# A change to a kernel

A Trainium2 kernel in raw Bass. Each change is traced through the code before it is run; then its result is given, and at the end why.

## The inputs

From the reference program:

~~~python
D_MODEL = 1024
BATCH = 1
SEQ = 1024
DEPTH = 1
HEAD_DIM = 64
DSA_HEADS = 8
IDX_HEADS = 8
IDX_DIM = 64
TOPK_MAX = 256
SWA_HEADS = 8
SWA_KV_HEADS = 2
WINDOW = 128
BLOCK = 128
MEM_TOKENS = 256
MEM_HEADS = 4
MEM_HEAD_DIM = D_MODEL // MEM_HEADS
D_MIX = (DSA_HEADS + SWA_HEADS) * HEAD_DIM
D_FF = 4 * D_MODEL
ROPE_THETA = 10000.0
LN_EPS = 1e-5
DEEPNORM_ALPHA = (2.0 * DEPTH) ** 0.25
DEEPNORM_BETA = (8.0 * DEPTH) ** -0.25
IN_SIZES = (DSA_HEADS * HEAD_DIM, HEAD_DIM, HEAD_DIM,
            IDX_HEADS * IDX_DIM, IDX_DIM, IDX_HEADS,
            SWA_HEADS * HEAD_DIM, SWA_KV_HEADS * HEAD_DIM, SWA_KV_HEADS * HEAD_DIM)
IN_COLS = sum(IN_SIZES)
kernel_name = "hymba_dsa_swa_sink_deepnorm_layer"
_drawn_inputs = setup_inputs
def setup_inputs(seed: int = 0) -> dict:
    key = jax.random.key(seed)
    ks = jax.random.split(key, 20)
    f32 = jnp.float32
    n = lambda k, shape, s: jax.random.normal(k, shape, f32) * s
    x = n(ks[0], (BATCH, SEQ, D_MODEL), 1.0)
    mem = n(ks[1], (BATCH, MEM_TOKENS, D_MODEL), 1.0)
    positions = jnp.broadcast_to(jnp.arange(SEQ, dtype=jnp.int32)[None, :], (BATCH, SEQ))
    return {
        "x": x,
        "mem": mem,
        "positions": positions,
        "w_in": n(ks[2], (DEPTH, D_MODEL, IN_COLS), D_MODEL ** -0.5),
        "b_in": n(ks[3], (DEPTH, IN_COLS), 0.01),
        "swa_sinks": n(ks[4], (DEPTH, SWA_HEADS), 0.5),
        "w_o": n(ks[5], (DEPTH, D_MIX, D_MODEL), D_MIX ** -0.5 * DEEPNORM_BETA),
        "ln1_g": 1.0 + n(ks[6], (DEPTH, D_MODEL), 0.02),
        "ln1_b": n(ks[7], (DEPTH, D_MODEL), 0.02),
        "wq_mem": n(ks[8], (DEPTH, D_MODEL, D_MODEL), D_MODEL ** -0.5),
        "wk_mem": n(ks[9], (DEPTH, D_MODEL, D_MODEL), D_MODEL ** -0.5),
        "wv_mem": n(ks[10], (DEPTH, D_MODEL, D_MODEL), D_MODEL ** -0.5),
        "wo_mem": n(ks[11], (DEPTH, D_MODEL, D_MODEL), D_MODEL ** -0.5 * DEEPNORM_BETA),
        "ln2_g": 1.0 + n(ks[12], (DEPTH, D_MODEL), 0.02),
        "ln2_b": n(ks[13], (DEPTH, D_MODEL), 0.02),
        "w_up": n(ks[14], (DEPTH, D_MODEL, D_FF), D_MODEL ** -0.5 * DEEPNORM_BETA),
        "w_down": n(ks[15], (DEPTH, D_FF, D_MODEL), D_FF ** -0.5 * DEEPNORM_BETA),
        "ln3_g": 1.0 + n(ks[16], (DEPTH, D_MODEL), 0.02),
        "ln3_b": n(ks[17], (DEPTH, D_MODEL), 0.02),
    }
def setup_inputs(seed=0):
    import zlib
    import numpy as np
    out = dict(_drawn_inputs(seed))
    spreads = {}
    factors = {'b_in': 8.0,
     'swa_sinks': 8.0,
     'ln1_g': 2.723,
     'ln1_b': 2.851,
     'ln2_g': 7.972,
     'ln2_b': 7.419,
     'ln3_g': 8.168,
     'ln3_b': 8.213}
    for name, (base, spread) in spreads.items():
        noise = np.random.default_rng([zlib.crc32(name.encode()), seed]).standard_normal(out[name].shape)
        drawn = base * np.exp(spread * noise) if base else spread * noise
        out[name] = __import__('jax').numpy.asarray(drawn.astype(out[name].dtype))
    for name, factor in factors.items():
        out[name] = (out[name] * factor).astype(out[name].dtype)
    return out
~~~

## The kernel

This version passes the check below. Parts that the changes do not touch are left out, as marked.

~~~python
import numpy as np
import concourse.bass as bass
from concourse import mybir
from concourse.alu_op_type import AluOpType as ALU
from contextlib import ExitStack
F32 = mybir.dt.float32
F32R = mybir.dt.float32r
I32 = mybir.dt.int32
U8 = mybir.dt.uint8
U16 = mybir.dt.uint16
BF16 = mybir.dt.bfloat16
ACT = mybir.ActivationFunctionType
AX = mybir.AxisListType
P = 128
SEQ = 1024
D = 1024
FF = 4096
HEAD = 64
HEADS = 8
MEM = 256
MEM_HEADS = 4
MEM_HEAD = D // MEM_HEADS
TOPK = 256
NT = SEQ // P
NK = D // P
HALF = 512
ALPHA = 2.0 ** 0.25
LN_EPS = 1e-5
SCALE = HEAD ** -0.5
# ... lines 30 to 32 left out
FIRST_TOPK_TILE = TOPK // P
V_COLS = HEADS + HEAD + 2 * HEAD
CHUNK = 2048
PIECES = 4
C_V, C_K, C_IQ, C_SQ, C_DQ = 0, 1, 2, 4, 6
C_MEM = 8
C_MIX = C_MEM + 4 * MEM_HEADS
# ... lines 40 to 50 left out
def rope_units():
    units = [(C_K, ("k", 0), hf) for hf in range(2)]
# ... lines 53 to 56 left out
ROPE = rope_units()
N_HALVES = 2 * len(ROPE)
N_ROPE_INDEX = 2 + 4
N_ROPE_SWA = N_ROPE_INDEX + 4
INDEX_HALF = 2 * N_ROPE_INDEX + 3
BESIDE_HALF = INDEX_HALF + (NT - FIRST_TOPK_TILE)
WIDE_HALF = BESIDE_HALF + 1
ROT = HEAD // 2
BIAS_COLUMN = {("k", 0): 0}
for _m in range(2):
    BIAS_COLUMN[("iq", _m)] = 2 + 2 * _m
    BIAS_COLUMN[("dq", _m)] = 6 + 2 * _m
# ... lines 69 to 112 stand in the diff
        last[c] = ("A", A_ROPE + 2 * r + 1)
    for h in range(MEM_HEADS):
        for what, use in enumerate((0, 1, 5, 9)):
            last[C_MEM + 4 * h + what] = ("A", A_MEM + 10 * h + use)
    for n in range(12):
# ... lines 118 to 128 left out
def build_layer(nc, a):
    def place(name, shape, dtype, kb):
        return nc.alloc_sbuf_tensor_at(name, shape, dtype, offset=base + int(kb * 1024))
    base = (nc.sbuf_base + 63) // 64 * 64
    ctx = ExitStack()
    with ctx:
        def sem(name):
            return ctx.enter_context(nc.semaphore(name))
# ... lines 137 to 141 left out
        w_lo = [place(f"w_lo{s}", [P, CHUNK], F32R, w_at[s] + 8) for s in range(4)]
        x_hi = place("x_hi", [P, NK, SEQ], F32R, 48)
        x_lo = place("x_lo", [P, NK, SEQ], F32R, 80)
        h_buf = place("h_buf", [P, NT, D], F32, 48)
        mem_hi = place("mem_hi", [P, NK, MEM], F32R, 80)
# ... lines 147 to 152 stand in the diff
        roped = [[place(f"roped{s}_{h}", [P, HALF], F32, (156, 191)[s] + 2 * h) for h in range(2)]
                 for s in range(2)]
        score, at = {}, 160.0
        for i in range(FIRST_TOPK_TILE, NT):
            score[i] = place(f"score{i}", [P, (i + 1) * P], F32, at)
# ... lines 158 to 164 left out
        b_v = place("b_v", [P, V_COLS], F32, 120)
        act_hi = place("act_hi", [P, NT, NK, P], F32R, 112)
        act_lo = place("act_lo", [P, NT, NK, P], F32R, 144)
        v_all = place("v_all", [P, NT, V_COLS], F32, 176.5)
        cos = place("cos", [P, SEQ], F32, 183)
# ... lines 170 to 181 stand in the diff
        minus_rank = place("minus_rank", [P, N_SEL], F32, 204.09375)
        sign = place("sign", [P, N_SEL], F32, 204.125)
        trial = place("trial", [P, N_SEL], I32, 204.15625)
        plain = place("plain", [P, N_SEL], I32, 204.1875)
        refused = place("refused", [P, N_SEL], I32, 204.21875)
        negative = place("negative", [P, N_SEL], F32, 204.25)
        threshold = place("threshold", [P, N_SEL], F32, 204.28125)
# ... lines 189 to 195 stand in the diff
        p_store = place("p_store", [P, NT, HALF], F32, 176.5)
        gamma = place("gamma", [P, D], F32, 192.5)
        beta = place("beta", [P, D], F32, 196.5)
        x_res = [place(f"x_res{s}", [P, HALF], F32, 200.5 + 2 * s) for s in range(2)]
        p_work = [place(f"p_work{s}", [P, HALF], F32, 200.5 + 2 * s) for s in range(2)]
# ... lines 201 to 203 left out
        ident = place("ident", [P, P], F32, 204.5)
        swa_mask = place("swa_mask", [P, 2 * P], F32, 205.5)
        causal = place("causal", [P, 2 * P], F32, 206.5)
        bias_qk = place("bias_qk", [P, 14], F32, 207.5)
        sinks = place("sinks", [P, HEADS], F32, 207.5625)
        neg_sinks = place("neg_sinks", [P, HEADS], F32, 207.59375)
# ... lines 210 to 224 left out
        banks = ctx.enter_context(nc.psum_tensor("banks", [P, 8 * HALF], F32))
        ring_a = [banks[:, s * HALF:(s + 1) * HALF] for s in range(2)]
        ring_l = [banks[:, (1 + s) * 2 * HALF:(2 + s) * 2 * HALF] for s in range(2)]
        ring_t = [banks[:, (6 + s) * HALF:(7 + s) * HALF] for s in range(2)]
# ... lines 229 to 231 left out
        i_full, i_free = sems("i_full", 3), sems("i_free", 3)
        l_full, l_free = sems("l_full", 2), sems("l_free", 2)
        t_full, t_free = sems("t_full", 2), sems("t_free", 2)
        a_full, a_free = sems("a_full", 2), sems("a_free", 2)
        def freed(eng, sem2, n):
            if n >= 2:
                eng.wait_ge(sem2[n % 2], n // 2)
        def filled(eng, sem2, n):
            eng.wait_ge(sem2[n % 2], n // 2 + 1)
        def emptied(eng, sem2, n):
            eng.wait_ge(sem2[n % 2], n // 2 + 1)
        def chunk_used(eng, c):
            if c == C_V:
                eng.wait_ge(v_full, NT)
# ... lines 246 to 257 stand in the diff
            if tile < NT:
# ... lines 259 to 269 stand in the diff
        q_split = sem("q_split")
        qk_stored = sems("qk_stored", 2)
        keys_in = sem("keys_in")
        q_in = sems("q_in", 3)
# ... lines 274 to 290 left out
        dve_step = sem("dve_step")
        kv_hi_done = sem("kv_hi_done")
        stored = sems("stored", 2)
        prob_done = sem("prob_done")
# ... lines 295 to 301 stand in the diff
        hi_done = sem("hi_done")
        x_res_in = sems("x_res_in", 2)
        gb_in = sem("gb_in")
        bn_done = sem("bn_done")
# ... lines 306 to 314 left out
        g_dram = nc.dram_tensor("g_dram", [NK, P, D], F32, kind="Internal").ap()
# ... lines 316 to 343 left out
        def _(sp):
            def load_gb(n):
                sp.dma_start(gamma[:], a["gamma"][n].partition_broadcast(P)).then_inc(gb_in, 16)
                sp.dma_start(beta[:], a["beta"][n].partition_broadcast(P)).then_inc(gb_in, 16)
            def load_queries(j):
                if j < NT - FIRST_TOPK_TILE:
# ... lines 350 to 366 stand in the diff
                        for m in range(2):
                            r0 = row + (2 * m + half) * P
                            sp.dma_start(q_tile[j % 3][d0:d0 + ROT, 4 * m:4 * m + 4, :].bitcast(F32),
                                         qk_dram[part, r0:r0 + P, i * P:(i + 1) * P]
# ... lines 371 to 377 stand in the diff
                for j in range(4):
                    for part, key in enumerate((key_hi[j], key_lo[j])):
                        for d0 in range(0, P, ROT):
                            r0 = d0 % HEAD // ROT * P + j * ROT
                            sp.dma_start(key[d0:d0 + ROT, :].bitcast(F32),
                                         qk_dram[part, r0:r0 + ROT, :]).then_inc(keys_in, 16)
            sp.dma_start(raw[0][:, 0:columns_of(0)], source_of(0)).then_inc(raw_in[0], 16)
            for k in range(4):
                sp.dma_start(x_raw[k][:], a["x_t"][k]).then_inc(x_in[k], 16)
            sp.dma_start(pos_i[:], a["positions"].partition_broadcast(P)).then_inc(pos_in, 16)
            sp.dma_start(inv_freq[:], a["inv_freq"]).then_inc(pos_in, 16)
            for k in range(4, 6):
                sp.dma_start(x_raw[k][:], a["x_t"][k]).then_inc(x_in[k], 16)
            sp.dma_start(raw[1][:], source_of(1)).then_inc(raw_in[1], 16)
            for k in range(6, NK):
                sp.dma_start(x_raw[k][:], a["x_t"][k]).then_inc(x_in[k], 16)
            sp.dma_start(b_v[:], a["bias_v"].partition_broadcast(P)).then_inc(consts_in, 16)
            sp.dma_start(sinks[:], a["sinks"].partition_broadcast(P)).then_inc(consts_in, 16)
            for name, tile in CONSTS:
                sp.dma_start(tile[:], a[name]).then_inc(consts_in, 16)
            att_loaded = 3
            for c in range(2, N_CHUNKS):
# ... lines 400 to 406 left out
                if c == C_MEM:
                    for j in range(3):
                        load_queries(NT - FIRST_TOPK_TILE + j)
                if c == C_MEM + 2:
# ... lines 411 to 417 stand in the diff
                if c == C_MIX + 2:
                    chunk_used(sp, C_MIX - 1)
                    for s in range(2):
                        sp.wait_ge(stored[s], 16 * 4 * MEM_HEADS)
                    attended(sp, 2 * NT - 1)
                    load_gb(0)
                if c == C_U + 1:
                    sp.wait_ge(ln_done, NT)
                    load_gb(1)
                if c == C_MLP + 2:
                    sp.wait_ge(ln_done, 2 * NT)
                    load_gb(2)
                if c == 2:
                    sp.wait_ge(v_w_ready, PIECES)
                else:
                    sp.wait_ge(w_ready, PIECES * (c - 2))
                dst = raw[c % 2][:, 0:columns_of(c)]
                if C_G <= c < C_MLP:
                    dst = dst.rearrange("p (k n) -> p k n", k=4)
                sp.dma_start(dst, source_of(c)).then_inc(raw_in[c % 2], 16)
            for t in range(NT):
                sp.wait_ge(ln_done, 2 * NT + t + 1)
                sp.dma_start(a["out"][t], h_buf[:, t, :]).then_inc(out_done, 16)
            sp.wait_ge(out_done, 16 * NT)
        @block.gpsimd
        def _(pool):
# ... lines 444 to 462 left out
        def _(pe):
# ... lines 464 to 504 left out
            def split_scores(dst, q, key, k0, width):
                for lo in range(0, width, HALF):
                    hi = min(lo + HALF, width)
                    pe.matmul(dst[:, lo:hi], q, key_hi[key][:, k0 + lo:k0 + hi], start=True, stop=False)
                    mm = pe.matmul(dst[:, lo:hi], q, key_lo[key][:, k0 + lo:k0 + hi], start=False, stop=True)
                return mm
# ... lines 511 to 521 left out
            def memory_product(use):
                h, what = divmod(use, 10)
                n = A_MEM + 10 * h
                m = n + what
                if use == 0:
                    pe.wait_ge(mem_lo_done, 1)
                pe.wait_ge(w_ready, PIECES * (C_MEM + 4 * h + (what if what < 2 else 2 + (what - 2) // 4)))
                freed(pe, a_free, m)
                dst = ring_a[m % 2]
                if what < 2:
                    wh, wl = parts_of(C_MEM + 4 * h + what, NK)
                    for j in range(2):
                        col = slice(j * P, (j + 1) * P)
                        mm = exact(dst[:, j * MEM:(j + 1) * MEM],
                                   [(wh[:, k, col], wl[:, k, col], mem_hi[:, k, :], mem_lo[:, k, :])
                                    for k in range(NK)])
                elif what < 6:
                    emptied(pe, a_free, n)
                    wh, wl = parts_of(C_MEM + 4 * h + 2, 2)
                    for j in range(2):
                        col = slice((2 * (what - 2) + j) * P, (2 * (what - 2) + j + 1) * P)
                        mm = exact(dst[:, j * MEM:(j + 1) * MEM],
                                   [(wh[:, k, col], wl[:, k, col], kv_hi[0][:, k, :], kv_lo[0][:, k, :])
                                    for k in range(2)])
                else:
                    emptied(pe, a_free, n + 1)
                    wh, wl = parts_of(C_MEM + 4 * h + 3, 2)
                    mt, half = divmod(what - 6, 2)
                    row = slice(mt * P, (mt + 1) * P)
                    col = slice(half * HALF, (half + 1) * HALF)
# ... lines 552 to 601 stand in the diff
                    for j in range(4):
                        mm = pe.transpose(ring_t[(n + g) % 2][:, j * P:(j + 1) * P],
                                          block_of(4 * g + j), ident[:])
                    mm.then_inc(t_full[(n + g) % 2], 1)
# ... lines 606 to 622 left out
            def product(g):
# ... lines 624 to 629 left out
                for kh in range(2):
                    wh, wl = parts_of(c + kh, 4)
                    mm = exact(ring_l[n % 2][:, 0:HALF],
                               [(act_hi[:, t, 4 * kh + k, :], act_lo[:, t, 4 * kh + k, :],
                                 wh[:, k, :], wl[:, k, :]) for k in range(4)],
                               first=(kh == 0), final=(kh == 1))
                mm.then_inc(l_full[n % 2], 1)
            def up(u):
# ... lines 638 to 643 left out
                for j in range(2):
                    n = A_UP + 2 * u + j
                    freed(pe, a_free, n)
                    col = slice(j * P, (j + 1) * P)
                    tiles = slice(4 * hf, 4 * hf + 4)
                    exact(ring_a[n % 2][:], [(wh[:, k, col], wl[:, k, col],
                                              act_hi[:, tiles, k, :], act_lo[:, tiles, k, :])
                                             for k in range(NK)]).then_inc(a_full[n % 2], 1)
            def down(u):
# ... lines 653 to 656 left out
                for tt in range(4):
# ... lines 658 to 660 left out
                    for half in range(2):
                        col = slice(half * HALF, (half + 1) * HALF)
                        mm = exact(ring_l[n % 2][:, col],
                                   [(hid_hi[u % 2][:, j, tok], hid_lo[u % 2][:, j, tok],
# ... lines 665 to 679 stand in the diff
                product(g)
                if g + 2 < NT:
                    turn_o(g + 2)
                if transposed_at(g):
# ... lines 684 to 692 left out
        def _(act):
            act.wait_ge(raw_in[0], 16)
            for p in range(PIECES):
                col = v_piece(p)
                act.activation(w_hi[0][:, col], raw[0][:, col], ACT.Copy).then_inc(v_w_rounded, 1)
            for k in range(NK):
                act.wait_ge(x_in[k], 16)
                act.activation(x_hi[:, k, :], x_raw[k][:], ACT.Copy).then_inc(x_hi_done, 1)
# ... lines 701 to 763 left out
            def round_mem():
                act.wait_ge(mem_in, 16)
                act.activation(mem_hi[:], mem_raw[:], ACT.Copy).then_inc(mem_hi_done, 1)
                for s in range(2):
                    act.wait_ge(qk_stored[s], 32 * len(ROPE))
            def move_memory(use):
                h, what = divmod(use, 10)
                m = A_MEM + use
                filled(act, a_full, m)
                if what < 2:
                    if h:
                        filled(act, a_full, m - 10 + 4)
                    act.activation(kv_hi[what][:], ring_a[m % 2][:], ACT.Copy).then_inc(kv_hi_done, 1)
                    return
                e = 8 * h + what - 2
                if e >= 2:
                    act.wait_ge(stored[e % 2], 16 * (e // 2))
                act.activation(stage_out[e % 2][:], ring_a[m % 2][:], ACT.Copy).then_inc(a_free[m % 2], 1)
                emptied(act, a_free, m)
                if what < 6:
                    k = 2 * (what - 2)
                    dst = g_dram[k:k + 2, :, h * MEM:(h + 1) * MEM].rearrange("k p n -> p k n")
                    src = stage_out[e % 2][:].rearrange("p (k n) -> p k n", k=2)
                else:
                    mt, half = divmod(what - 6, 2)
# ... lines 789 to 826 stand in the diff
                    count_wide(wide_bit_counted(n), unread_wide)
            def round_groups(n, t):
                for g in range(2):
                    filled(act, t_full, n + g)
# ... lines 831 to 847 left out
            for g in range(N_GEMM):
                stage, ch, t = g // (2 * NT), g // NT % 2, g % NT
                if stage == 1:
                    dst = p_store[:, t, :] if ch == 0 else p_work[t % 2][:]
# ... lines 852 to 855 left out
                    for hh in range(2):
                        col = slice(hh * MEM, (hh + 1) * MEM)
# ... lines 858 to 896 left out
        def _(dve):
# ... lines 898 to 1134 left out
            def set_wide(k):
                wide = slice(WIDE, N_SEL)
                at = {}
                def weigh():
                    dve.wait_ge(wide_counted, (TOP_BIT - k + 1) * (N_SEL - WIDE))
                    at["level"] = then(dve.tensor_tensor(level[:, wide], count[:, wide], offset[:, wide],
                                                         ALU.add))
                def find():
                    dve.wait_ge(dve_step, at["level"])
                    at["found"] = then(dve.tensor_scalar(refused[:, wide], level[:, wide], 0.0,
                                                         float(1 << k), ALU.is_lt, ALU.mult))
                def apply():
                    dve.wait_ge(dve_step, at["found"])
                    set_next(wide, k).then_inc(trial_ready, 1)
                    if k == 0:
                        wide_set[0] = True
                return [weigh, find, apply]
# ... lines 1152 to 1154 left out
            def select_for(us):
                while us > 0 and len(selected) < NT:
                    cost, tile = next(selection, (1e9, None))
                    us -= cost
                    if tile is not None:
                        selected.add(tile)
                    if pending:
                        pending.pop(0)()
# ... lines 1163 to 1165 left out
            def select_until(i):
                while i not in selected:
                    tile = next(selection)[1]
                    if tile is not None:
                        selected.add(tile)
# ... lines 1171 to 1176 left out
            def split_mem():
# ... lines 1178 to 1180 left out
                for s in range(2):
                    dve.wait_ge(qk_stored[s], 32 * len(ROPE))
                dve.wait_ge(dve_step, steps[0])
                place_now[0] = 1
            def split_memory(use):
                h, kv = divmod(use, 10)
                if kv < 2:
                    m = A_MEM + use
# ... lines 1189 to 1226 stand in the diff
                    dve.wait_ge(sink_done, tile + 1)
                    chain(dve.tensor_tensor(total, total, sink_exp[:], ALU.add))
                chain(dve.reciprocal(inv_sum[:], total))
                attended(dve, tile)
                col = HEADS * HEAD if tile < NT else 0
                dve.tensor_tensor(h_buf[:, tile % NT, col:col + HEADS * HEAD]
                                  .rearrange("p (h d) -> p h d", h=HEADS),
# ... lines 1234 to 1255 stand in the diff
                    dve.wait_ge(hi_done, count + g + 1)
                    dve.tensor_tensor(act_lo[:, t, 4 * g:4 * g + 4, :], ring_t[(n + g) % 2][:],
                                      act_hi[:, t, 4 * g:4 * g + 4, :].bitcast(F32), ALU.subtract)\
                        .then_inc(t_free[(n + g) % 2], 1)
# ... lines 1260 to 1282 left out
            def mem_probs(g):
                ch, t = divmod(g - 2 * NT, NT)
                dst = p_store[:, t, :] if ch == 0 else p_work[t % 2][:]
# ... lines 1286 to 1386 left out
    at = np.cumsum([0, HEADS * HEAD, HEAD, HEAD, HEADS * HEAD, HEAD, HEADS, HEADS * HEAD, 2 * HEAD, 2 * HEAD])
    w, b = w_in[0], b_in[0]
    names = ("dq", "dk", "dv", "iq", "ik", "iw", "sq", "sk", "sv")
    part = {n: (w[:, at[i]:at[i + 1]], b[at[i]:at[i + 1]]) for i, n in enumerate(names)}
# ... lines 1391 to 1434 left out
~~~

## The check

Each version is built for the chip and then run in the instruction-level simulator with its race detector on. The run must end, and the outputs must be finite and agree with the reference within bounds. A version can fail by a data race, a semaphore race, a deadlock, NaN or inf, wrong values, a read of memory that it has not written, or a refusal by the build. The simulator fills memory that was never written with NaN and refuses most reads of bytes that still belong to an earlier tile. The race detector takes semaphore waits and drains, with what follows from them, as order. Queue order serves between TensorE's matmuls and transposes, except in the row-tile case below; on another engine it does not order a compute instruction's write after an earlier compute instruction's read, whatever the distance. It also counts as data races, when nothing orders them, two engines on one PSUM bank and 32-partition quadrant, reads included; two matmuls from different row tiles of one tiling mode into one bank and quadrant; and two Pool instructions in which different Q7 cores both read or both write the same 16 partitions, the cores being counted from each operand's start partition. A wait on an engine's compute instruction covers its earlier compute instructions. Most reads of SBUF or PSUM bytes last written under another tensor's name are refused, padding included.

## Change 1, to the kernel above

~~~diff
--- before.py
+++ after.py
@@ -69,44 +69,56 @@
     BIAS_COLUMN[("sq", _m)] = 10 + 2 * _m
 HEAD_ROW = {"keys": 0, "iq": 2 * P, "D": 6 * P, "S": 10 * P}
 IDX = [(i, h) for i in range(FIRST_TOPK_TILE, NT) for h in range(HEADS)]
-ATT = [("S", i, h) for i in range(NT) for h in range(HEADS)]
-ATT += [("D", i, h) for i in range(NT) for h in range(HEADS)]
-def keys_of(unit):
-    kind, i, _ = unit
-    if kind == "D":
-        return 0, i + 1
+PAIR = 2
+SWA = [(i, h) for i in range(NT) for h in range(0, HEADS, PAIR)]
+NS = len(SWA)
+PAIRS = HEADS // PAIR
+DSA = [(i, h) for i in range(NT) for h in range(HEADS)]
+ND = len(DSA)
+BAND = 2 * P
+def band_of(i):
     return (i - 1, 2) if i else (0, 1)
+def tile_at(n):
+    return n // PAIRS if n < NS else NT + (n - NS) // HEADS
 A_ROPE = 0
 A_MEM = A_ROPE + N_HALVES
 A_ATT = A_MEM + 10 * MEM_HEADS
 A_UP = A_ATT + NT
 L_ATT = 0
-L_GEMM = L_ATT + len(ATT)
+L_GEMM = L_ATT + ND
 L_DOWN = L_GEMM + 3 * 2 * NT
-T_ATT = []
-_n = 0
-for _u in ATT:
-    T_ATT.append(_n)
-    _n += (keys_of(_u)[1] + 3) // 4
+T_SWA = 0
+T_DSA = []
+_n = T_SWA + NS
+for _i, _h in DSA:
+    T_DSA.append(_n)
+    _n += (_i + 4) // 4
 T_O = _n
 T_STAGE = T_O + 2 * NT
 N_SEL = NT - FIRST_TOPK_TILE
-WIDE = N_SEL - 2
+WIDE = N_SEL - 3
 TOP_BIT = 30
 SIGN_BIT = -(1 << 31)
 def wide_bit_beside_rope(v):
     return TOP_BIT - (v - WIDE_HALF) if WIDE_HALF <= v < N_HALVES else None
 def wide_bit_counted(n):
-    bit = TOP_BIT - (N_HALVES - WIDE_HALF) - n // 3
-    return bit if n >= 0 and n % 3 == 0 and bit >= 0 else None
-MEM_UNIT = 4
-def mem_step(n):
-    first, count = 8, 10 * MEM_HEADS
-    spread = NT * HEADS - first
-    for use in range(count):
-        if first + use * spread // count == n:
-            return use
-    return None
+    done = N_HALVES - WIDE_HALF
+    j = 2 * (n + 1) // 3
+    return TOP_BIT - done - j if n >= 0 and 3 * j // 2 == n and j <= TOP_BIT - done else None
+MEM_STEP = 2
+BUDGET_SWA = 1.5
+FIRST_PRODUCT = 3
+def product_steps():
+    cost = [48, 48] + 4 * [12] + 4 * [12]
+    total, at, steps = MEM_HEADS * sum(cost), 0, {}
+    for use in range(10 * MEM_HEADS):
+        n = FIRST_PRODUCT + (NS - FIRST_PRODUCT) * at // total
+        steps.setdefault(n, []).append(use)
+        at += cost[use % 10]
+    return steps
+PRODUCTS = product_steps()
+def products_at(n):
+    return PRODUCTS.get(n, [])
 def last_uses():
     last = {}
     for r, (c, _, _) in enumerate(ROPE):
@@ -147,6 +159,8 @@
         mem_lo = place("mem_lo", [P, NK, MEM], F32R, 88)
         logit = [place(f"logit{s}", [P, SEQ], F32, 96 + 4 * s) for s in range(2)]
         prob_t = [place(f"prob_t{s}", [P, SEQ], F32, 104 + 4 * s) for s in range(2)]
+        band_logit = [place(f"band_logit{s}", [P, PAIR * BAND], F32, 96 + 2 * s) for s in range(4)]
+        band_prob_t = [place(f"band_prob_t{s}", [P, PAIR * BAND], F32, 104 + 2 * s) for s in range(4)]
         key_hi = [place(f"key_hi{j}", [P, SEQ], F32R, 112 + 8 * j) for j in range(4)]
         key_lo = [place(f"key_lo{j}", [P, SEQ], F32R, 116 + 8 * j) for j in range(4)]
         q_tile = [place(f"q_tile{s}", [P, HEADS, P], F32R, 144 + 4 * s) for s in range(3)]
@@ -170,12 +184,13 @@
         sin = place("sin", [P, SEQ], F32, 187)
         rot_part = place("rot_part", [P, HALF], F32, 195)
         prob = [place(f"prob{s}", [P, SEQ], F32, 183 + 4 * s) for s in range(2)]
+        band_prob = [place(f"band_prob{s}", [P, PAIR * BAND], F32, 183 + 2 * s) for s in range(4)]
         kv_hi = [place(f"kv_hi{s}", [P, 2, MEM], F32R, 191 + 4 * s) for s in range(2)]
         kv_lo = [place(f"kv_lo{s}", [P, 2, MEM], F32R, 193 + 4 * s) for s in range(2)]
         stage_out = [place(f"stage_out{s}", [P, HALF], F32, 199 + 2 * s) for s in range(2)]
         q_hi = [place(f"q_hi{s}", [P, HALF], F32R, 199 + 2 * s) for s in range(2)]
-        neg_max = place("neg_max", [P, len(ATT)], F32, 203)
-        sums = place("sums", [P, len(ATT)], F32, 203.5)
+        neg_max = place("neg_max", [P, 2 * NT * HEADS], F32, 203)
+        sums = place("sums", [P, 2 * NT * HEADS], F32, 203.5)
         sink_exp = place("sink_exp", [P, HEADS], F32, 204)
         inv_sum = place("inv_sum", [P, HEADS], F32, 204.03125)
         count = place("count", [P, N_SEL], F32, 204.0625)
@@ -189,7 +204,7 @@
         ties = place("ties", [P, N_SEL], F32, 204.3125)
         level = place("level", [P, N_SEL], F32, 204.34375)
         offset = place("offset", [P, N_SEL], F32, 204.375)
-        unread_wide = [place(f"unread_wide{s}", [P, SEQ], BF16, 97 + 4 * s) for s in range(2)]
+        unread_wide = [place(f"unread_wide{s}", [P, SEQ], BF16, 60 + 4 * s) for s in range(3)]
         unread = [[place(f"unread{e}_{s}", [P, SEQ], U8, (197, 156)[e] + s) for s in range(2)] for e in range(2)]
         is_tie = unread[1][0]
         tie_rank = place("tie_rank", [P, SEQ], U16, 158)
@@ -246,12 +261,13 @@
                 return
             ring, n = LAST_USE[c]
             filled(eng, a_full if ring == "A" else l_full, n)
-        swa_out = [ring_l[s][:, HALF:] for s in range(2)]
+        ring_s = [banks[:, (2 + s) * HALF:(3 + s) * HALF] for s in range(3)]
+        swa_out = banks[:, 5 * HALF:6 * HALF]
         def indexed(eng, sem3, n):
             eng.wait_ge(sem3[n % 3], n // 3 + 1)
         def attended(eng, tile):
             if tile < NT:
-                eng.wait_ge(swa_full, tile + 1)
+                eng.wait_ge(swa_multiplied, PAIRS * (tile + 1))
             else:
                 filled(eng, a_full, A_ATT + tile - NT)
         def normalised(eng, tile):
@@ -259,11 +275,11 @@
                 eng.wait_ge(swa_free, tile + 1)
             else:
                 emptied(eng, a_free, A_ATT + tile - NT)
-        def multiplied(eng, n):
-            if n % HEADS == HEADS - 1:
-                attended(eng, n // HEADS)
+        def multiplied(eng, d):
+            if d % HEADS == HEADS - 1:
+                attended(eng, NT + d // HEADS)
             else:
-                eng.wait_ge(pv_done, n // HEADS * (HEADS - 1) + n % HEADS + 1)
+                eng.wait_ge(pv_done, d // HEADS * (HEADS - 1) + d % HEADS + 1)
         v_full = sem("v_full")
         v_done = sem("v_done")
         q_rounded = sem("q_rounded")
@@ -295,7 +311,9 @@
         pv_done = sem("pv_done")
         trial_ready = sem("trial_ready")
         wide_counted = sem("wide_counted")
-        swa_full = sem("swa_full")
+        swa_scored = sem("swa_scored")
+        swa_masked = sem("swa_masked")
+        swa_multiplied = sem("swa_multiplied")
         swa_free = sem("swa_free")
         sink_sum = sem("sink_sum")
         sink_done = sem("sink_done")
@@ -350,17 +368,19 @@
                     row, i = HEAD_ROW["iq"], FIRST_TOPK_TILE + j
                     units = N_ROPE_INDEX
                 else:
-                    kind, i, _ = ATT[(j - (NT - FIRST_TOPK_TILE)) * HEADS]
-                    row = HEAD_ROW[kind]
-                    units = N_ROPE_SWA if kind == "S" else len(ROPE)
+                    swa, i = j < NT - FIRST_TOPK_TILE + NT, (j - (NT - FIRST_TOPK_TILE)) % NT
+                    row = HEAD_ROW["S" if swa else "D"]
+                    units = N_ROPE_SWA if swa else len(ROPE)
                 for s in range(2):
                     sp.wait_ge(qk_stored[s], 64 * (units // 2))
                 if j >= 3:
-                    last = (j - 2) * HEADS - 1
-                    if last < len(IDX):
-                        indexed(sp, i_full, last)
+                    before = j - 3 - (NT - FIRST_TOPK_TILE)
+                    if before < 0:
+                        indexed(sp, i_full, (j - 2) * HEADS - 1)
+                    elif before < NT:
+                        sp.wait_ge(swa_scored, PAIRS * (before + 1))
                     else:
-                        filled(sp, l_full, L_ATT + last - len(IDX))
+                        filled(sp, l_full, L_ATT + (before - NT) * HEADS + HEADS - 1)
                 for part in range(2):
                     for half in range(2):
                         d0 = part * HEAD + half * ROT
@@ -371,7 +391,7 @@
                                          .rearrange("(h d) t -> d h t", d=ROT)).then_inc(q_in[j % 3], 16)
             def mem_unit(c):
                 use = 10 * ((c - C_MEM) // 4) + (0, 1, 5, 9)[(c - C_MEM) % 4]
-                return next(n for n in range(NT * HEADS) if mem_step(n) == use)
+                return next(n for n in range(NS) if use in products_at(n))
             def load_keys():
                 for s in range(2):
                     sp.wait_ge(qk_stored[s], 64)
@@ -411,7 +431,7 @@
                     chunk_used(sp, C_MEM - 1)
                     sp.dma_start(mem_raw[:], a["mem_t"]).then_inc(mem_in, 16)
                 if C_MEM + 2 < c <= C_MIX + 2:
-                    ahead = 2 * NT if c == C_MIX + 2 else 3 + (mem_unit(c - 3) - 1) // HEADS
+                    ahead = 2 * NT if c == C_MIX + 2 else 3 + tile_at(mem_unit(c - 3) - 1)
                     while att_loaded < ahead:
                         load_queries(NT - FIRST_TOPK_TILE + att_loaded)
                         att_loaded += 1
@@ -552,50 +572,75 @@
                     mm = exact(dst[:], [(kv_hi[1][:, k, row], kv_lo[1][:, k, row], wh[:, k, col], wl[:, k, col])
                                         for k in range(2)])
                 mm.then_inc(a_full[m % 2], 1)
-            def scores(n):
-                kind, i, h = ATT[n]
-                k0, nk = keys_of(ATT[n])
-                key = 0 if kind == "D" else 2 + h // (HEADS // 2)
-                j = NT - FIRST_TOPK_TILE + n // HEADS
+            def swa_scores(g):
+                i, h = SWA[g]
+                k0, nk = band_of(i)
+                j = NT - FIRST_TOPK_TILE + i
                 pe.wait_ge(q_in[j % 3], 128 * (j // 3 + 1))
-                m = L_ATT + n
+                if g == 0:
+                    pe.wait_ge(wide_counted, (N_HALVES - WIDE_HALF) * (N_SEL - WIDE))
+                if g >= 3:
+                    pe.wait_ge(swa_masked, g - 2)
+                for e in range(PAIR):
+                    mm = split_scores(ring_s[g % 3][:, e * BAND:(e + 1) * BAND], q_tile[j % 3][:, h + e, :],
+                                      2 + h // (HEADS // 2), k0 * P, nk * P)
+                mm.then_inc(swa_scored, 1)
+            def swa_turn(g):
+                nk = band_of(SWA[g][0])[1]
+                pe.wait_ge(prob_done, g + 1)
+                m = T_SWA + g
+                freed(pe, t_free, m)
+                for b in range(PAIR * nk):
+                    e, j = divmod(b, nk)
+                    mm = pe.transpose(ring_t[m % 2][:, b * P:(b + 1) * P],
+                                      band_prob[g % 4][:, e * BAND + j * P:e * BAND + (j + 1) * P], ident[:])
+                mm.then_inc(t_full[m % 2], 1)
+            def swa_values(g):
+                i, h = SWA[g]
+                k0, nk = band_of(i)
+                if h == 0 and i:
+                    normalised(pe, i - 1)
+                emptied(pe, t_free, T_SWA + g)
+                v0 = HEADS + HEAD + HEAD * (h // (HEADS // 2))
+                for b in range(PAIR * nk):
+                    e, j = divmod(b, nk)
+                    mm = pe.matmul(swa_out[:, (h + e) * HEAD:(h + e + 1) * HEAD],
+                                   band_prob_t[g % 4][:, b * P:(b + 1) * P],
+                                   v_all[:, k0 + j, v0:v0 + HEAD], start=(j == 0), stop=(j == nk - 1))
+                mm.then_inc(swa_multiplied, 1)
+            def scores(d):
+                i, h = DSA[d]
+                nk = i + 1
+                j = NT - FIRST_TOPK_TILE + NT + i
+                pe.wait_ge(q_in[j % 3], 128 * (j // 3 + 1))
+                m = L_ATT + d
                 freed(pe, l_free, m)
-                if n == 0:
-                    pe.wait_ge(wide_counted, (N_HALVES - WIDE_HALF) * (N_SEL - WIDE))
+                if d == 0:
+                    pe.wait_ge(swa_masked, NS)
                 if nk * P > HALF:
                     normalised(pe, NT - 1)
-                split_scores(ring_l[m % 2], q_tile[j % 3][:, h, :], key, k0 * P, nk * P)\
-                    .then_inc(l_full[m % 2], 1)
-            def turn_probs(n):
-                nk = keys_of(ATT[n])[1]
-                pe.wait_ge(prob_done, n + 1)
+                split_scores(ring_l[m % 2], q_tile[j % 3][:, h, :], 0, 0, nk * P).then_inc(l_full[m % 2], 1)
+            def turn_probs(d):
+                nk = DSA[d][0] + 1
+                pe.wait_ge(prob_done, NS + d + 1)
                 for g in range((nk + 3) // 4):
-                    m = T_ATT[n] + g
+                    m = T_DSA[d] + g
                     freed(pe, t_free, m)
                     for j in range(4 * g, min(4 * g + 4, nk)):
                         mm = pe.transpose(ring_t[m % 2][:, (j % 4) * P:(j % 4 + 1) * P],
-                                          prob[n % 2][:, j * P:(j + 1) * P], ident[:])
+                                          prob[d % 2][:, j * P:(j + 1) * P], ident[:])
                     mm.then_inc(t_full[m % 2], 1)
-            def times_values(n):
-                kind, i, h = ATT[n]
-                k0, nk = keys_of(ATT[n])
-                if kind == "S":
-                    dst, done = swa_out[i % 2], swa_full
-                    if h == 0 and i >= 2:
-                        normalised(pe, i - 2)
-                else:
-                    m = A_ATT + i
-                    dst, done = ring_a[m % 2], a_full[m % 2]
-                    if h == 0:
-                        freed(pe, a_free, m)
-                for g in range((nk + 3) // 4):
-                    emptied(pe, t_free, T_ATT[n] + g)
-                v0 = HEADS if kind == "D" else HEADS + HEAD + HEAD * (h // (HEADS // 2))
-                for j in range(nk):
-                    mm = pe.matmul(dst[:, h * HEAD:(h + 1) * HEAD],
-                                   prob_t[n % 2][:, j * P:(j + 1) * P],
-                                   v_all[:, k0 + j, v0:v0 + HEAD], start=(j == 0), stop=(j == nk - 1))
-                mm.then_inc(done if h == HEADS - 1 else pv_done, 1)
+            def times_values(d):
+                i, h = DSA[d]
+                m = A_ATT + i
+                if h == 0:
+                    freed(pe, a_free, m)
+                for g in range((i + 4) // 4):
+                    emptied(pe, t_free, T_DSA[d] + g)
+                for j in range(i + 1):
+                    mm = pe.matmul(ring_a[m % 2][:, h * HEAD:(h + 1) * HEAD], prob_t[d % 2][:, j * P:(j + 1) * P],
+                                   v_all[:, j, HEADS:HEADS + HEAD], start=(j == 0), stop=(j == i))
+                mm.then_inc(a_full[m % 2] if h == HEADS - 1 else pv_done, 1)
             def turn_tile(n, block_of):
                 for g in range(2):
                     freed(pe, t_free, n + g)
@@ -665,15 +710,26 @@
                                      wh[:, j, col], wl[:, j, col]) for j in range(2)])
                     mm.then_inc(l_full[n % 2], 1)
             project_pairs(0, len(ROPE))
-            for n in range(len(ATT) + 3):
-                if n < len(ATT):
-                    scores(n)
-                if 0 <= n - 2 < len(ATT):
-                    turn_probs(n - 2)
-                if 0 <= n - 3 < len(ATT):
-                    times_values(n - 3)
-                if mem_step(n) is not None:
-                    memory_product(mem_step(n))
+            for n in range(NS + ND + 3):
+                if n < NS:
+                    swa_scores(n)
+                elif n < NS + ND:
+                    scores(n - NS)
+                uses = products_at(n)
+                for use in uses[0:1]:
+                    memory_product(use)
+                if 0 <= n - 3 < NS:
+                    swa_turn(n - 3)
+                if 0 <= n - 2 - NS < ND:
+                    turn_probs(n - 2 - NS)
+                for use in uses[1:2]:
+                    memory_product(use)
+                if 0 <= n - 4 < NS:
+                    swa_values(n - 4)
+                if 0 <= n - 3 - NS:
+                    times_values(n - 3 - NS)
+                for use in uses[2:]:
+                    memory_product(use)
             turn_o(0)
             turn_o(1)
             for g in range(N_GEMM):
@@ -789,38 +845,72 @@
                     dst = u_dram[2 * h + mt, :, half * HALF:(half + 1) * HALF]
                     src = stage_out[e % 2][:]
                 act.dma_start(dst, src).then_inc(stored[e % 2], 16)
-            def exp_unit(n):
-                width = keys_of(ATT[n])[1] * P
-                emptied(act, l_free, L_ATT + n)
-                if n >= 2:
-                    filled(act, t_full, T_ATT[n - 1] - 1)
-                act.activation(prob[n % 2][:, 0:width], logit[n % 2][:, 0:width], ACT.Exp, scale=-1.0,
-                               bias=neg_max[:, n:n + 1], accum_out=sums[:, n:n + 1]).then_inc(prob_done, 1)
-            def move_probs(n):
-                nk = keys_of(ATT[n])[1]
-                if n >= 2:
-                    multiplied(act, n - 2)
+            def swa_exp(g):
+                i, h = SWA[g]
+                width = band_of(i)[1] * P
+                act.wait_ge(swa_masked, g + 1)
+                if g >= 4:
+                    filled(act, t_full, T_SWA + g - 4)
+                for e in range(PAIR):
+                    col = slice(i * HEADS + h + e, i * HEADS + h + e + 1)
+                    ex = act.activation(band_prob[g % 4][:, e * BAND:e * BAND + width],
+                                        band_logit[g % 4][:, e * BAND:e * BAND + width], ACT.Exp, scale=-1.0,
+                                        bias=neg_max[:, col], accum_out=sums[:, col])
+                ex.then_inc(prob_done, 1)
+            def swa_move(g):
+                if g >= 4:
+                    act.wait_ge(swa_multiplied, g - 3)
+                m = T_SWA + g
+                filled(act, t_full, m)
+                w = PAIR * band_of(SWA[g][0])[1] * P
+                act.activation(band_prob_t[g % 4][:, 0:w], ring_t[m % 2][:, 0:w], ACT.Copy)\
+                    .then_inc(t_free[m % 2], 1)
+            def exp_unit(d):
+                i, h = DSA[d]
+                width = (i + 1) * P
+                col = slice((NT + i) * HEADS + h, (NT + i) * HEADS + h + 1)
+                emptied(act, l_free, L_ATT + d)
+                if d >= 2:
+                    filled(act, t_full, T_DSA[d - 1] - 1)
+                else:
+                    for g in (NS - 4 + 2 * d, NS - 3 + 2 * d):
+                        filled(act, t_full, T_SWA + g)
+                act.activation(prob[d % 2][:, 0:width], logit[d % 2][:, 0:width], ACT.Exp, scale=-1.0,
+                               bias=neg_max[:, col], accum_out=sums[:, col]).then_inc(prob_done, 1)
+            def move_probs(d):
+                nk = DSA[d][0] + 1
+                if d >= 2:
+                    multiplied(act, d - 2)
+                else:
+                    act.wait_ge(swa_multiplied, NS - 2 + 2 * d)
                 for g in range((nk + 3) // 4):
-                    m = T_ATT[n] + g
+                    m = T_DSA[d] + g
                     filled(act, t_full, m)
                     w = min(4, nk - 4 * g) * P
-                    act.activation(prob_t[n % 2][:, g * HALF:g * HALF + w], ring_t[m % 2][:, 0:w],
+                    act.activation(prob_t[d % 2][:, g * HALF:g * HALF + w], ring_t[m % 2][:, 0:w],
                                    ACT.Copy).then_inc(t_free[m % 2], 1)
             def exp_sinks(tile):
                 act.wait_ge(sink_sum, tile + 1)
                 act.activation(sink_exp[:], sink_exp[:], ACT.Exp).then_inc(sink_done, 1)
-            for n in range(len(ATT) + 2):
-                if n == MEM_UNIT:
+            for n in range(NS + ND + 3):
+                if n == MEM_STEP:
                     round_mem()
-                if mem_step(n - 1) is not None:
-                    move_memory(mem_step(n - 1))
-                if 0 <= n - 1 < len(ATT):
-                    exp_unit(n - 1)
-                if 0 <= n - 2:
-                    move_probs(n - 2)
-                last = n - 3
-                if last % HEADS == HEADS - 1 and 0 <= last and ATT[last][0] == "S":
-                    exp_sinks(last // HEADS)
+                for use in products_at(n - 1)[2:]:
+                    move_memory(use)
+                if n >= PAIRS and n % PAIRS == 1 and n // PAIRS <= NT:
+                    exp_sinks(n // PAIRS - 1)
+                if 0 <= n - 1 < NS:
+                    swa_exp(n - 1)
+                elif 0 <= n - 1 - NS < ND:
+                    exp_unit(n - 1 - NS)
+                for use in products_at(n)[0:1]:
+                    move_memory(use)
+                if 0 <= n - 3 < NS:
+                    swa_move(n - 3)
+                if 0 <= n - 2 - NS < ND:
+                    move_probs(n - 2 - NS)
+                for use in products_at(n)[1:2]:
+                    move_memory(use)
                 if wide_bit_counted(n) is not None:
                     if n == 0:
                         chunk_used(act, C_MEM - 1)
@@ -1189,38 +1279,49 @@
                     dve.wait_ge(kv_hi_done, 2 * h + kv + 1)
                     dve.tensor_tensor(kv_lo[kv][:], ring_a[m % 2][:], kv_hi[kv][:].bitcast(F32),
                                       ALU.subtract).then_inc(a_free[m % 2], 1)
-            def mask_logits(n):
-                kind, i, h = ATT[n]
-                if kind == "D":
-                    select_until(i)
-                width = keys_of(ATT[n])[1] * P
-                if kind == "S":
-                    mask = swa_mask[:, 2 * P - width:]
-                    start = neg_sinks[:, h:h + 1]
+            def swa_mask_logits(g):
+                i, h = SWA[g]
+                width = band_of(i)[1] * P
+                dve.wait_ge(swa_scored, g + 1)
+                if g >= 4:
+                    dve.wait_ge(prob_done, g - 3)
+                for e in range(PAIR):
+                    col = slice(i * HEADS + h + e, i * HEADS + h + e + 1)
+                    part = slice(e * BAND, e * BAND + width)
+                    ins = dve.tensor_tensor_reduce(band_logit[g % 4][:, part], ring_s[g % 3][:, part],
+                                                   swa_mask[:, BAND - width:], -SCALE, neg_sinks[:, h + e:h + e + 1],
+                                                   ALU.add, ALU.min, neg_max[:, col])
+                ins.then_inc(swa_masked, 1)
+            def mask_logits(d):
+                i, h = DSA[d]
+                select_until(i)
+                width = (i + 1) * P
+                col = slice((NT + i) * HEADS + h, (NT + i) * HEADS + h + 1)
+                mask = causal[:, 2 * P - width:] if i < FIRST_TOPK_TILE else score[i][:]
+                m = L_ATT + d
+                filled(dve, l_full, m)
+                if d >= 2:
+                    dve.wait_ge(prob_done, NS + d - 1)
                 else:
-                    mask = causal[:, 2 * P - width:] if i < FIRST_TOPK_TILE else score[i][:]
-                    start = 3.0e38
-                m = L_ATT + n
-                filled(dve, l_full, m)
-                if n >= 2:
-                    dve.wait_ge(prob_done, n - 1)
-                dve.tensor_tensor_reduce(logit[n % 2][:, 0:width], ring_l[m % 2][:, 0:width], mask,
-                                         -SCALE, start, ALU.add, ALU.min, neg_max[:, n:n + 1])\
+                    dve.wait_ge(prob_done, NS - 2 + 2 * d)
+                dve.tensor_tensor_reduce(logit[d % 2][:, 0:width], ring_l[m % 2][:, 0:width], mask,
+                                         -SCALE, 3.0e38, ALU.add, ALU.min, neg_max[:, col])\
                     .then_inc(l_free[m % 2], 1)
             def add_sinks(tile):
-                emptied(dve, l_free, L_ATT + tile * HEADS + HEADS - 1)
+                dve.wait_ge(swa_masked, PAIRS * (tile + 1))
                 if tile:
                     normalised(dve, tile - 1)
                 dve.tensor_tensor(sink_exp[:], neg_max[:, tile * HEADS:(tile + 1) * HEADS], sinks[:],
                                   ALU.add).then_inc(sink_sum, 1)
             def normalise(tile):
                 if tile < NT:
-                    src, free = swa_out[tile % 2], swa_free
+                    src, free = swa_out, swa_free
+                    dve.wait_ge(prob_done, PAIRS * (tile + 1))
                 else:
                     m = A_ATT + tile - NT
                     src, free = ring_a[m % 2][:], a_free[m % 2]
+                    dve.wait_ge(prob_done, NS + (tile - NT + 1) * HEADS)
                 total = sums[:, tile * HEADS:(tile + 1) * HEADS]
-                dve.wait_ge(prob_done, (tile + 1) * HEADS)
                 if tile:
                     normalised(dve, tile - 1)
                 if tile < NT:
@@ -1234,22 +1335,25 @@
                                   src.rearrange("p (h d) -> p h d", h=HEADS),
                                   inv_sum[:].rearrange("p (h o) -> p h o", o=1)
                                   .to_broadcast([P, HEADS, HEAD]), ALU.mult).then_inc(free, 1)
-            for n in range(len(ATT) + 4):
-                if n < len(ATT):
-                    mask_logits(n)
-                if n == MEM_UNIT:
+            for n in range(NS + ND + 4):
+                if n >= 2 * PAIRS and n % PAIRS == 0 and n // PAIRS <= NT + 1:
+                    normalise(n // PAIRS - 2)
+                if n >= PAIRS and n % PAIRS == 0 and n // PAIRS <= NT:
+                    add_sinks(n // PAIRS - 1)
+                last = n - 4 - NS
+                if last >= 0 and last % HEADS == HEADS - 1:
+                    normalise(NT + last // HEADS)
+                if n < NS:
+                    swa_mask_logits(n)
+                elif n < NS + ND:
+                    mask_logits(n - NS)
+                if n == MEM_STEP:
                     split_mem()
-                last = n - 2
-                if last >= 0 and last % HEADS == HEADS - 1 and last < NT * HEADS:
-                    add_sinks(last // HEADS)
-                last = n - 4
-                if last >= 0 and last % HEADS == HEADS - 1:
-                    normalise(last // HEADS)
-                if mem_step(n - 1) is not None:
-                    split_memory(mem_step(n - 1))
+                for use in products_at(n - 1):
+                    split_memory(use)
                 if wide_bit_counted(n - 2) is not None:
                     pending.extend(set_wide(wide_bit_counted(n - 2)))
-                select_for(1.3)
+                select_for(BUDGET_SWA if n < NS else 1.3)
                 flush()
             def low_groups(n, t, count):
                 for g in range(2):
~~~

### Trace

1. Hunks in order.
 - Constants: `ATT` becomes `SWA` (NS=32 pairs) and `DSA` (ND=64 units). `WIDE = N_SEL - 3`. `wide_bit_counted` and the memory product schedule (`PRODUCTS`, `MEM_STEP = 2`) are new.
 - Placement: four `band_logit`, `band_prob_t` and `band_prob` slots at 96, 104 and 183 KiB. `unread_wide` becomes three tiles at 60, 64 and 68.
 - PSUM: `ring_s` is banks 2, 3, 4; `swa_out` is bank 5.
 - Semaphores: `swa_scored`, `swa_masked`, `swa_multiplied` replace `swa_full`.
 - SP: query reuse waits and `ahead`.
 - PE: `swa_scores`, `swa_turn`, `swa_values`, the DSA routines, the step loop.
 - ACT: `swa_exp`, `swa_move`, DSA forms, the step loop.
 - DVE: `swa_mask_logits`, `add_sinks`, `normalise`, the step loop.

2. Constants. `NT`=8, `FIRST_TOPK_TILE`=2, so `N_SEL`=6 and `WIDE`=3: tiles 5, 6, 7 are wide. The count of rope units follows from `N_ROPE_SWA`=10 plus four dq units, so 14 units and `N_HALVES`=28. `INDEX_HALF`=15, `BESIDE_HALF`=21, `WIDE_HALF`=22, so 6 bits (30 to 25) go beside rope. `wide_bit_counted`: n=0 gives j=0, 0==0, bit 24. n=1 gives j=4//3=1, 3//2=1, bit 23. n=2 gives j=2, 3≠2, None. n=3 gives bit 22, n=4 bit 21. The last, j=24, falls at n=36, before `select_until(2)` at n=48. So bits now come on adjacent steps, where the old form gave n=0, 3, 6.

3. Placement. Is `unread_wide` at 60 on live `h_buf` bytes? `h_buf` tile 3 is 60 to 64 KiB, tile 4 64 to 68, tile 5 68 to 72. Each bf16 tile is 1024×2 = 2 KiB, the first half of a row. `normalise` for SWA writes columns 512 on, 62 to 64 for tile 3, so the halves are disjoint. DSA writes columns 0 to 511 of tile 3 at n=32+4+31=67, after the last count, which `weigh` waits for on DVE. Closed for these accesses. The buffers used for three wide tiles beside rope are on left-out lines.

4. PSUM. Does a ring slot get rewritten before its read? `swa_scores(3)` returns to bank 2 and waits `swa_masked, 1`, which follows DVE's read for g=0. Each pair takes 2×256 columns = one bank; `start=True` groups in the bank are finished one after the other on PE, as the two loops over `e` are sequential. DSA `scores(0)` waits `swa_masked, NS`, and only widths above 512 reach bank 5 or 3; those wait `normalised(pe, NT - 1)`. `swa_values` at h=0 waits `normalised(pe, i - 1)` before bank 5 is overwritten. Closed by those waits.

5. Band slots. `swa_exp(4)` rewrites `band_prob[0]` after `filled(act, t_full, 0)`, the transposes of g=0. `swa_mask_logits(4)` waits `prob_done, 1`. `swa_move(4)` waits `swa_multiplied, 1`. At the handover, DSA `prob0` at 183 to 187 covers band slots 0 and 1 (g=28, 29); `exp_unit(0)` waits `filled` for NS-4 and NS-3, the same pair. Closed.

6. Now the run order of three queues over the first steps, with the wide search. ACT ends step n with `count_wide(wide_bit_counted(n), unread_wide)`. DVE does `pending.extend(set_wide(wide_bit_counted(n - 2)))` late in step n, then `select_for` and `flush()`. Counting bit 23 needs the trial that `set_next(wide, 24).then_inc(trial_ready, 1)` writes, since each trial depends on the previous count. The wait inside `count_wide` is left out, but a search bit cannot be counted against a threshold not yet set.
 - ACT step 0: counts bit 24; its trial comes from the rope phase.
 - ACT step 1: `swa_exp(0)`, then counts bit 23.
 - DVE step 2: extends `pending` with `set_wide(24)`. Step 1 extends nothing, because n-2=-1 gives None.
 So ACT step 1 cannot finish until DVE reaches the tail of its step 2. Does anything earlier in DVE step 2 need a later ACT step?

7. DVE step 2 in order: `normalise` and `add_sinks` do not fire (n<4). `swa_mask_logits(2)` waits `swa_scored, 3`; PE step 2 issues that with no wait on ACT beyond `wide_counted` 6×3=18 from the rope phase. Then:
 `if n == MEM_STEP:`
 `    split_mem()`
 with `MEM_STEP = 2`. This comes before the extension of `pending`. `split_mem` makes the low part of the memory tokens, whose semaphore `mem_lo_done` PE waits for in `memory_product(0)`. Its operand `mem_hi` is written by ACT in `round_mem`: `act.activation(mem_hi[:], mem_raw[:], ACT.Copy).then_inc(mem_hi_done, 1)`. The three lines at the head of `split_mem` are left out, but the low part is raw minus rounded, so DVE has to wait for `mem_hi_done`; without it the subtraction would race ACT.

8. Where does ACT issue `round_mem`? `if n == MEM_STEP: round_mem()` at the start of ACT step 2, behind the count at the end of ACT step 1. The circle is then:
 - ACT step 1, count of bit 23, waits for `set_wide(24)`'s `trial_ready`;
 - that is queued on DVE behind `split_mem` of step 2;
 - `split_mem` waits for `mem_hi_done`;
 - `mem_hi_done` comes from ACT step 2, behind the count of bit 23.
 The Trainium skill's PSUM page states that the ScalarE and VectorE queues are strict FIFO, so neither engine can step past its blocked head.

9. Could something break the circle? `pending.pop(0)` in `select_for` runs only after the extension, so nothing pops `set_wide(24)` earlier. `weigh` waits for (30-24+1)×3=21, which ACT step 0 satisfies, so it is not the missing link. In the earlier form, `MEM_UNIT`=4 put `round_mem` after the count at n=3, whose trial came from DVE step 2, before `split_mem` at DVE step 4; the next count at n=6 came later than ACT step 4. There the chain had slack; here `MEM_STEP` sits exactly between the count at n=1 and its trial. The suspicion stands.

10. Remaining adjacent pairs. ACT step 4 counts bit 21, needing DVE step 5; DVE step 5 needs `prob_done, 2` from ACT step 2 and `split_memory` for `products_at(4)`, moved by ACT in step 4 ahead of its count. PE `swa_scores(5)` needs `swa_masked, 3`, and PE step 4 needs `t_free` from `swa_move(0)` at ACT step 3. Later steps close; only the one at n=2 crosses.

11. Weighing: banks, band slots and the handover are guarded. The circular wait in steps 6 to 8 is met on every schedule, at the second SWA step, before any output. It rests on two left-out waits (trial and `mem_hi_done`) that data flow requires. The forecast is that ACT and DVE stop for ever.

Verdict before the run: it deadlocks (chance of passing: 14 in 100).

### Result

The version deadlocked.

~~~text
DeadlockException: Deadlock detected!
simulate(): machine quiescent with 14 timeline(s) still parked — deadlock:
  Core 0: DVE waits for ACT, ACT waits for DVE.
  Core 0: DVE is stuck at I-13023 (TensorTensor, kernel.py:1269): mem_hi_done (Sem141) is 0 and must be >= 1. ACT I-10804 (Activation, kernel.py:822) would add 1, but comes 4 instructions after I-10799, where ACT is stuck.
  Core 0: ACT is stuck at I-10799 (EventSemaphore, just before kernel.py:788): trial_ready (Sem159) is 7 and must be >= 8. DVE I-13048 (TensorScalarPtr, kernel.py:1115) would add 1, but comes
~~~

## Trying a fix

Steps 6 to 8 found this circle. ACT at I-10799 needs `trial_ready` 8 to count bit 23; DVE I-13048 would supply it behind `split_mem`, stuck at I-13023 on `mem_hi_done` 0; ACT I-10804, `round_mem`, stands behind that count. `MEM_STEP = 2` set it off; rounding must precede the count.

~~~diff
--- before.py
+++ after.py
@@ -894,5 +894,5 @@
                 act.activation(sink_exp[:], sink_exp[:], ACT.Exp).then_inc(sink_done, 1)
             for n in range(NS + ND + 3):
-                if n == MEM_STEP:
+                if n == MEM_STEP - 1:
                     round_mem()
                 for use in products_at(n - 1)[2:]:
~~~

`round_mem` now runs at the head of ACT step 1, before bit 23 is counted, so DVE step 2 passes `split_mem` and can supply trial 8. Its printed waits, `mem_in` and `qk_stored`, likely need only work of the rope phase. Adjacent counts at steps 3 and 4, 6 and 7 have their memory moves ahead of them. The remaining risk is a race or stale tile that the deadlock hid, in `unread_wide` or on left-out lines. Chance of passing: 66 in 100.

The patched version passed the check.

The run confirms that the cycle is gone and that no other fault stood behind it in this check; the patched version was not run on a chip. It cures the fault, with ACT now waiting for `mem_in` before `swa_exp(0)`. "rounding must precede the count" is too strong: `split_mem()` could instead follow `flush()` on DVE, if the left-out `flush()` issues all that is pending; this is untested. "have their memory moves ahead of them" fails at step 7: use 5 moves in ACT step 8. The forecast's "likely" guessed at left-out lines.

## Why change 1 failed

The rule is that two in-order queues that wait on each other finish only if the waits, put in queue order, form no circle; the FIFO queues come from the Trainium skill's PSUM page. In the earlier kernel `MEM_UNIT = 4`, with counts three steps apart, let the trial for the count at n=3 go out ahead of `split_mem()`, and `round_mem()` stood ahead of the count at n=6.

By the code the waits themselves form the cycle, so a chip would hang too (not run).

The trace in hindsight. The forecast was right, and steps 6 to 8 decided it. Steps 6 and 7 inferred the waits on `trial_ready` and `mem_hi_done` from left-out lines; the message settles both. Step 2's 28 halves also leaned on left-out rope units; the reported count of trials fits six bits beside rope. Step 10 followed by hand only the count at n=4, so its "Later steps close" went beyond what it showed; the patched version passed with that part of the schedule unchanged.

To carry over. When a change moves waits or their answers on two in-order queues, as when it packs a dependent search onto adjacent steps, place every answer and every cross-queue wait in queue order. Check that no wait stands ahead of an answer that the other queue needs before it can meet that wait.
